# A change to a kernel

A Trainium2 kernel in Tile. Each change is traced through the code before it is run; then its result is given, and at the end why.

## The inputs

From the reference program:

~~~python
D_MODEL = 1024
BATCH = 1
SEQ = 256
DEPTH = 1
LRU_WIDTH = 1024
LRU_HEADS = 16
LRU_HEAD_DIM = LRU_WIDTH // LRU_HEADS
LRU_CONV = 4
LRU_C = 8.0
HYENA_WIDTH = 1024
HYENA_ORDER = 2
HYENA_CONV = 3
FILTER_EMB = 33
FILTER_BANDS = (FILTER_EMB - 1) // 2
FILTER_HIDDEN = 64
DECAY_FAST = 0.3
DECAY_SLOW = 1.5
DECAY_TARGET = 1e-2
N_BRANCHES = 2
IN_COLS = 2 * LRU_WIDTH + (HYENA_ORDER + 1) * HYENA_WIDTH + N_BRANCHES * D_MODEL
N_EXPERTS = 16
CAPACITY_FACTOR = 2
D_FF_EXPERT = 2 * D_MODEL
EPS = 1e-6
DEPTH_2 = 2
CHUNK = 64
N_MEM = 256
HEAD_DIM = 64
A_HEADS = 6
A_WIDTH = A_HEADS * HEAD_DIM
A_DECAY_LORA = 32
A_ICLR_LORA = 32
A_VRES_LORA = 32
A_GATE_LORA = 64
A_GN_EPS = 64e-5
A_PROJ = 3 * A_WIDTH + A_DECAY_LORA + A_ICLR_LORA + A_GATE_LORA
B_HEADS = 6
B_WIDTH = B_HEADS * HEAD_DIM
B_PREV_CHUNKS = 8
B_BAND = (B_PREV_CHUNKS + 1) * CHUNK
REL_MAX = 256
N_REL = CHUNK - 1 + REL_MAX + 1
C_GROUPS = 4
C_GROUP_DIM = 64
C_WIDTH = C_GROUPS * C_GROUP_DIM
X_HEADS = 4
def setup_inputs(seed=0):
    out = dict(first_inputs(seed))
    for name, value in second_inputs(seed + 1).items():
        if name != "x":
            out[name + "_2"] = value
    return out
def setup_inputs(seed=0):
    import zlib
    import numpy as np
    out = dict(_drawn_inputs(seed))
    spreads = {}
    factors = {'g_mix': 3.905,
     'lru_b_r': 8.0,
     'lru_b_i': 8.0,
     'conv_b_b': 8.0,
     'filt_b1': 5.806,
     'filt_b2': 2.816,
     'filt_freq': 8.0,
     'g_ffn': 3.399,
     'g_final': 4.459,
     'a_k_k_2': 8.0,
     'a_gn_b_2': 6.207,
     'b_q_gain_2': 5.756,
     'b_k_gain_2': 5.164,
     'norm_cross_2': 4.269,
     'norm_mem_2': 2.908,
     'x_q_gain_2': 4.378,
     'x_k_gain_2': 4.433}
    for name, (base, spread) in spreads.items():
        noise = np.random.default_rng([zlib.crc32(name.encode()), seed]).standard_normal(out[name].shape)
        drawn = base * np.exp(spread * noise) if base else spread * noise
        out[name] = __import__('jax').numpy.asarray(drawn.astype(out[name].dtype))
    for name, factor in factors.items():
        out[name] = (out[name] * factor).astype(out[name].dtype)
    return out
~~~

## The kernel

This version passes the check below. Parts that the changes do not touch are left out, as marked.

~~~python
import itertools
import math
from contextlib import ExitStack, contextmanager
import numpy as np
import concourse.bass as bass
import concourse.tile as tile
from concourse import mybir
from concourse.masks import make_identity
F32 = mybir.dt.float32
F32R = mybir.dt.float32r
BF16 = mybir.dt.bfloat16
AF = mybir.ActivationFunctionType
OP = mybir.AluOpType
PSUM = bass.MemoryType.PSUM
AX = mybir.AxisListType.X
P = 128
T = 256
D = 1024
KT = 8
CW = 2048
# ... lines 21 to 24 left out
def lay_A(w):
    K, N = w.shape
    return np.ascontiguousarray(
        w.reshape(K // 512, 4, 128, N // 512, 512).transpose(3, 0, 2, 1, 4)).reshape(-1, 128, CW)
# ... lines 29 to 36 left out
def filter_constants():
# ... lines 38 to 42 left out
    lo, hi = math.log(1e-2) / 1.5, math.log(1e-2) / 0.3
    deltas = np.abs(np.linspace(lo, hi, D, dtype=f32))
    decay = np.exp(-t * deltas[None, :]).astype(f32)
    return z, decay
# ... lines 47 to 53 left out
VEC1 = [("g_mix", 8), ("caw", 32), ("cab", 8), ("cbw", 72), ("cbb", 24), ("br", 16), ("bi", 16),
        ("lam", 16), ("fbias", 16), ("fb1", 1), ("fb2", 1), ("ff0", 1), ("ff1", 1), ("sgn", 1), ("g_ffn", 8),
# ... lines 56 to 97 left out
def pack(inputs):
    I = {k: np.asarray(v) for k, v in inputs.items()}
# ... lines 100 to 107 left out
    A["lru_w"] = np.ascontiguousarray(bd.transpose(1, 0, 2, 3, 4)).reshape(2, 128, CW)
    vec = {
# ... lines 110 to 115 left out
        "g_ffn": col(I["g_ffn"][0]), "g_final": col(I["g_final"]),
    }
    A["vec1"] = np.concatenate([vec[n] for n, _ in VEC1], axis=1)
    z, decay = filter_constants()
# ... lines 120 to 127 left out
    A["decay"] = np.ascontiguousarray(decay.reshape(128, 2, D))
    A["dft"] = dft_constants()
# ... lines 130 to 147 left out
    A["memT"] = np.ascontiguousarray(I["mem_2"][0].T.reshape(KT, 128, T).transpose(1, 0, 2)).reshape(128, CW)
# ... lines 149 to 166 left out
    full = np.where((ki // 64 <= qi // 64)[None, None], rel[:, :, idx], np.float32(-1e30))
# ... lines 168 to 172 left out
    for l in range(2):
        vec = {n: col(S(n)[l]) for n in ("norm_ffn1", "norm_mix", "norm_cross", "norm_mem", "norm_ffn2")}
        vec.update(mu=col(S("a_mu")[l][np.r_[1152:1280, 384:1152, 0:384]]), w0=col(S("a_w0")[l]), a0=col(S("a_a0")[l]), k_k=col(S("a_k_k")[l]),
# ... lines 176 to 181 left out
    A["w_gate"] = I["w_gate"][0].reshape(16, KT, 128, CW)
    A["w_up"] = I["w_up"][0].reshape(16, KT, 128, CW)
    A["w_down"] = np.ascontiguousarray(
        I["w_down"][0].reshape(16, 4, 4, 128, 2, 512).transpose(0, 2, 4, 3, 1, 5)).reshape(16, 4, 2, 128, CW)
    A["g_final"] = np.ascontiguousarray(np.broadcast_to(I["g_final"][None, :], (128, D)))
    return A
def run(g):
    for _ in g:
        pass
# ... lines 191 to 201 stand in the diff
        nc = s.nc
        pool = lambda n, b, **k: ctx.enter_context(tc.tile_pool(name=n, bufs=b, **k))
        s.const = pool("const", 1)
        s.ring = pool("ring", 4)
        s.spl = pool("spl", 3)
        s.sm = pool("sm", 2)
        s.t2 = pool("t2", 5)
        s.acc = pool("acc", 6, space=PSUM)
        s.tr = pool("tr", 2, space=PSUM)
        s.ident = s.const.tile([P, P], F32, name="ident")
        make_identity(nc, s.ident)
# ... lines 213 to 218 stand in the diff
        return s.t2.tile(shape, dt, name="tmp", tag="tmp")
    def bank(s, shape, name="acc"):
        return s.acc.tile(shape, F32, name=name, tag="acc")
    def trb(s, shape, name="trb"):
        return s.tr.tile(shape, F32, name=name, tag="tr")
    def load_vec(s, key, spec, pool=None):
# ... lines 225 to 229 left out
    def wload(s, ap, shape=None):
        t = s.ring.tile([P, CW], F32, name="wc", tag="ring")
# ... lines 232 to 234 left out
    def wload2(s, ap, n):
        t = s.ring.tile([P, CW], F32, name="wc", tag="ring")
        s.nc.sync.dma_start(t[:, :n], ap)
        return t[:, :n]
    def wsplit(s, w, eng=None):
        n = w.shape[1]
        h = s.spl.tile([P, 1024], F32R, name="wh")
        l = s.spl.tile([P, 1024], F32R, name="wl")
        s.nc.scalar.copy(h[:, :n], w)
# ... lines 244 to 250 left out
    def split2(s, src, h, l):
        s.nc.scalar.copy(h, src)
# ... lines 253 to 279 left out
    def rs_pow(s, ss, scale, eps, n):
        nc = s.nc
        ms = s.sm.tile([P, n], F32, name="ms", tag=f"ms{n}")
        nc.vector.tensor_scalar(ms, ss, scale, eps, op0=OP.mult, op1=OP.add)
        r = s.sm.tile([P, n], F32, name="rs", tag=f"rs{n}")
        s.powed = nc.gpsimd.tensor_tensor(r, ms, s.neghalf[:, :n], op=OP.pow)
        return r
    def to_T(s, src, g, h, l, kps=range(4)):
        nc = s.nc
        for kp in kps:
# ... lines 290 to 294 left out
            for j in range(2):
                k = 2 * kp + j
                a = nc.scalar.activation(h[:, k, :], ps[:, j, :], AF.Copy, scale=g(k))
# ... lines 298 to 300 left out
    def turn(s, g):
        s.hT = [s.late.tile([P, KT, T], F32R, name=n, tag=n) for n in ("hTh", "hTl")]
# ... lines 303 to 325 left out
    def lin_T_steps(s, ap, xT, evac, early=False):
        ps = s.bank([P, 2, T])
# ... lines 328 to 340 left out
    def braid(s, *gens):
        live = [[0, n, i, g] for i, (g, n) in enumerate(gens)]
        while live:
            e = min(live, key=lambda e: ((e[0] + 0.5) / e[1], e[2]))
            e[0] += 1
            if next(e[3], StopIteration) is StopIteration:
                live.remove(e)
    def lin_A_steps(s, aps, xT, kts, evac, cols=512):
        pss = [s.bank([P, cols], name=f"lA{t}") for t in range(2)]
        n = 0
        def halves():
# ... lines 352 to 357 left out
        for p in halves():
            h, l = [v.rearrange("p (k c) -> p k c", c=cols) for v in p]
            for i, (w, x) in enumerate(((h, xT[0]), (h, xT[1]), (l, xT[0]))):
                for kk in range(2):
                    for t in range(2):
                        s.nc.tensor.matmul(pss[t], x[:, n + kk, t * P:t * P + P], w[:, kk, :],
                                           start=n + kk + i == 0, stop=i == 2 and n + kk == kts - 1)
# ... lines 365 to 372 left out
        with s.tc.tile_pool(name="phmix", bufs=1) as s.sl:
# ... lines 374 to 376 left out
    def mixer(s):
        nc, A, vec = s.nc, s.A, s.nc.vector
        V, VS = s.V1 = s.load_vec("vec1", VEC1, s.sl)
        first = s.slot("X", "first", [P, 1472])
        fs, hid1, hid = first[:, 0:448], first[:64, 448:704], first[:, 704:960]
        dfwd = first[:, 960:1472].rearrange("p (i c) -> p i c", c=P)
        nc.scalar.dma_start(fs, A["filt_small"])
        for b in range(2):
# ... lines 385 to 396 stand in the diff
            a, k = s.tmp([n, T]), s.tmp([n, T])
            vec.tensor_scalar(a, ps[:n, :], b, f, op0=OP.add, op1=OP.mult)
            yield
            magic = 1.5 * 2.0 ** 23
            eng.tensor_scalar(k, a, float(1.0 / (2 * math.pi)), magic, op0=OP.mult, op1=OP.add)
            eng.tensor_scalar(k, k, -magic, None, op0=OP.add)
# ... lines 403 to 417 left out
        hn = s.slot("z", "hn", [P, 2, D])
        r = s.rstd_halves(s.x)
        next(sir1)
        for b in range(2):
            cs = slice(512 * b, 512 * b + 512)
            first = [nc.scalar.activation(hn[:, 0, cs], s.x[:, 0, cs], AF.Copy, scale=r[:, 0:1]),
                     vec.tensor_scalar(hn[:, 1, cs], s.x[:, 1, cs], r[:, 1:2], None, op0=OP.mult), s.powed]
        hT = (s.slot("hTh", "hTh", [P, KT, T], F32R), s.slot("hTl", "hTl", [P, KT, T], F32R))
        with after(first):
            next(sir1)
# ... lines 428 to 430 left out
            nc.sync.dma_start(dfwd, A["dft"][:, 0:4])
            nc.sync.dma_start(dft, A["dft"][:, 4:8])
        with after(first):
# ... lines 434 to 443 left out
            dr = [s.sl.tile([P, 4, P], F32R, name=f"dft{i}") for i in range(2)]
            s.split2(dfwd, *dr)
        def halves(q, xh, xl, out):
            pe, po = s.bank([P, 512]), s.bank([P, 512])
# ... lines 448 to 452 left out
            nc.scalar.copy(t, two)
            vec.tensor_tensor(out(0), one, t, op=OP.add)
            vec.tensor_tensor(out(1), one, t, op=OP.subtract)
        def spectrum(n, K, *sds):
            w3 = s.wload2(A["filt_w3"][n], 1024)
            if n == 0:
                nc.sync.dma_start(decay, A["decay"])
            w3h, w3l = s.wsplit(w3)
            def taps(q, b):
                cs = slice(512 * b, 512 * b + 512)
                sd = s.slot(sds[b], "sd", [P, 2, 2, 512], F32R)
                for rr in range(2):
                    ps = s.bank([P, 512])
                    s.mm3(ps, [v[:, rr, :] for v in hr[q]], (w3h[:, cs], w3l[:, cs]), True, True)
                    t = s.tmp([P, 512])
                    vec.tensor_tensor(t, ps, decay[:, rr, cs], op=OP.mult)
                    s.split2(t, sd[:, 0, rr, :], sd[:, 1, rr, :])
                return lambda: halves(q, sd[:, 0], sd[:, 1], lambda f: K[q][:, f, cs])
# ... lines 471 to 480 left out
        def conv(dst, taps, wname, ch0, b):
            nt = 24 if wname == "cbw" else 8
            def evac(ps):
                for c in range(2):
                    y, ch = dst[:, c, :], ch0 + c
                    for sh, i in taps:
                        if sh == 0:
                            nc.scalar.activation(y, ps[:, c, :], AF.Identity, bias=V(b, ch),
                                                 scale=V(wname, nt * i + ch))
                    for sh, i in taps:
# ... lines 491 to 494 left out
                        elif sh > 0:
# ... lines 496 to 503 left out
        def table(dst, src, fn):
            with after(lasts):
                i = nc.scalar.activation(dst, src, fn)
            return i
        def lru(d, xa, hA, slots, th=None):
            R, G = [s.slot(q, "lru", [P, KT, T]) for q in slots[:2]]
            lw = s.wload(A["lru_w"][d]).rearrange("p (g t c) -> p g t c", g=2, t=8)
            for j in range(4):
                for g, dst, bn in ((0, R, "br"), (1, G, "bi")):
                    ps = s.bank([P, 2, T])
                    for c in range(2):
                        nc.tensor.matmul(ps[:, c, :], lw[:, g, 2 * j + c, :], xa[:, 2 * j + c, :], start=True, stop=True)
# ... lines 516 to 518 left out
                nc.gpsimd.tensor_tensor(pair(G, j), pair(G, j), pair(xa, j), op=OP.mult)
                yield
            th = s.slot(slots[2], "lru", [P, KT, T]) if th is None else th
            for k in range(8):
                lasts.append(nc.scalar.activation(th[:, k, :], R[:, k, :], AF.Tanh, scale=sp[:, 8 * d + k:8 * d + k + 1]))
# ... lines 524 to 526 left out
            for k in range(8):
                with after(lasts):
                    exps.append(nc.scalar.activation(R[:, k, :], R[:, k, :], AF.Exp,
                                                     scale=sp2[:, 8 * d + k:8 * d + k + 1]))
# ... lines 531 to 533 left out
            st = 0 if d == 0 else T - 1
            Ms = [s.tmp([P, 2, T]) for _ in range(4)]
            for j, M in enumerate(Ms):
                vec.scalar_tensor_tensor(M, pair(R, j), 1.0, pair(th, j), op0=OP.add, op1=OP.mult)
                with after(exps):
                    lasts.append(nc.scalar.activation(pair(th, j), pair(th, j), AF.Sqrt))
            yield
            for j, M in enumerate(Ms):
                vec.tensor_scalar(M, M, -1.0, 1.0, op0=OP.mult, op1=OP.add)
                vec.scalar_tensor_tensor(pair(th, j), pair(R, j), 1.0, pair(th, j), op0=OP.add, op1=OP.mult)
                nc.gpsimd.memset(pair(th, j)[:, :, st:st + 1], 1.0)
                vec.tensor_tensor(pair(G, j), pair(G, j), pair(th, j), op=OP.mult)
                for k in (2 * j, 2 * j + 1):
                    if d == 0:
                        vec.tensor_tensor_scan(hA[:, k, :], M[:, k % 2, :], G[:, k, :], 0.0, op0=OP.mult, op1=OP.add)
# ... lines 549 to 551 left out
                if d == 1:
                    nc.gpsimd.tensor_tensor(pair(hA, j), pair(hA, j), pair(th, j), op=OP.add)
                yield
        def forward(z, K, us, sds):
            def turn(b):
                sd = s.slot(sds[b], "sd", [P, 2, 2, 512], F32R)
                for rr in range(2):
# ... lines 559 to 561 left out
                    nc.scalar.copy(sd[:, 0, rr, :], ps)
                    vec.tensor_tensor(sd[:, 1, rr, :], ps, sd[:, 0, rr, :].bitcast(F32), op=OP.subtract)
                return sd
            sd = turn(0)
            yield
            for b in range(2):
                cs = slice(512 * b, 512 * b + 512)
                U = s.slot(us, "U", [P, 4, 512])
                for q in range(2):
                    halves(q, sd[:, 0], sd[:, 1], lambda f: U[:, 2 * q + f, :])
                    yield
                if b == 0:
                    sd = turn(1)
                    yield
                Y = []
                for f in range(2):
                    ur, ui, kr, ki = U[:, f, :], U[:, 2 + f, :], K[0][:, f, cs], K[1][:, f, cs]
# ... lines 579 to 593 left out
        def backward(n, j, z, K, xg):
            ps = s.bank([P, 2, 2, P])
            for c in range(2):
                ks = slice((2 * j + c) * P, (2 * j + c + 1) * P)
                for rr in range(2):
                    for q in range(2):
                        nc.tensor.matmul(ps[:, c, rr, :], K[q][:, rr, ks], dft[:, 2 * q + rr, :],
# ... lines 601 to 610 left out
        K = [s.slot(f"K{q}", f"K{q}", [P, 2, D]) for q in range(2)]
        z = s.slot("z", "z", [P, KT, T])
        with after(first):
            lam = VS("lam")
            e, q1, q2, pl, sp, sp2 = [s.sm.tile([P, 16], F32, name=f"sv{i}", bufs=1) for i in range(6)]
            vec.scalar_tensor_tensor(e, lam, -1.0, lam, op0=OP.mult, op1=OP.max)
            with after(sins):
                nc.scalar.activation(e, e, AF.Exp, scale=-1.0)
# ... lines 619 to 623 left out
            for kk in (15, 13, 11, 9, 7, 5, 3, 1):
                nc.gpsimd.tensor_tensor(pl, pl, q2, op=OP.mult)
                nc.gpsimd.tensor_scalar(pl, pl, 1.0 / kk, None, op0=OP.add)
# ... lines 627 to 631 left out
            def zx():
                yield from proj([chunk(4 + j) for j in range(4)], hT,
                                lambda j: conv(pair(z, j), tapb, "cbw", 2 * j, "cbb"))
                yield from proj([chunk(j) for j in range(4)], hT,
                                lambda j: conv(pair(xa, j), tapa, "caw", 2 * j, "cab"))
            xa = s.slot("xa", "xa", [P, KT, T])
            zx = zx()
            for _ in range(LEAD):
                next(zx)
            s.braid((zx, 16 - LEAD), (spectrum(0, K, "sd", "L1"), 5))
        hA = s.slot("hA", "hA", [P, KT, T])
        scan0 = lru(0, xa, hA, ("L0", "L1"), hA)
        xg = s.slot("X", "xg", [P, KT, T])
# ... lines 645 to 647 left out
        def scan_a():
            for _ in range(8):
                next(scan0)
                yield
        s.braid((forward(z, K, "U", ("sd", "sd")), 12), (scan_a(), 8), (gate_in(0, xg), 8))
# ... lines 653 to 658 left out
        xg1 = s.slot("U", "xg", [P, KT, T])
        s.braid((back(0, xg), 4), (scan0, 5), (gate_in(1, xg1), 8))
        xg = xg1
        ga = s.slot("X", "ga", [P, KT, T])
        def gates(dst, c0, fn):
            return proj([chunk(c0 + j) for j in range(4)], hT,
                        lambda j: lambda ps: gts.append(table(pair(dst, j), ps, fn)))
        gts = []
        def gates_a():
            yield from gates(ga, 20, AF.Sigmoid)
            lasts.extend(gts)
        scan1 = lru(1, xa, hA, ("L0", "L1", "K1"))
        def scan_b():
            for _ in range(6):
                next(scan1)
                yield
        s.braid((gates_a(), 8), (scan_b(), 6))
        ha = (s.slot("sd", "hAh", [P, KT, T], F32R), s.slot("xa", "hAl", [P, KT, T], F32R))
        def gate_a(j):
            def evac(ps):
                g = s.tmp([P, 2, T])
                gts.append(table(g, ps, AF.Gelu_apprx_tanh))
                vec.tensor_tensor(pair(hA, j), pair(hA, j), g, op=OP.mult)
                s.split2(pair(hA, j), pair(ha[0], j), pair(ha[1], j))
            return evac
        gate_a = proj([chunk(16 + j) for j in range(4)], hT, gate_a)
        for g in (scan1, scan1, gate_a, scan1, scan1) + (gate_a, gate_a, scan1) * 3:
            next(g, None)
        run(gate_a)
        K = [s.slot(f"K{q}", f"K{q}", [P, 2, D]) for q in range(2)]
        m = s.slot("hA", "m", [P, KT, T])
        s.braid((proj([("w_a_out", j) for j in range(4)], ha,
                      lambda j: lambda ps: vec.tensor_tensor(pair(m, j), ps, pair(ga, j), op=OP.mult)), 8),
                (spectrum(1, K, "L0", "L1"), 5))
        gb = s.slot("X", "gb", [P, KT, T])
        lasts[:] = gts
        gate_b = gates(gb, 24, AF.Sigmoid)
        def most():
            for _ in range(6):
                next(gate_b)
                yield
        s.braid((forward(z, K, "decay", ("L0", "L1")), 12), (most(), 6))
        zz = (s.slot("sd", "zh", [P, KT, T], F32R), s.slot("xa", "zl", [P, KT, T], F32R))
        s.braid((gate_b, 2), (back(1, xg, zz), 4))
        mm = (s.slot("K0", "mh", [P, KT, T], F32R), s.slot("K1", "ml", [P, KT, T], F32R))
# ... lines 704 to 711 left out
        def w_o(b):
            def evac(t, ps):
                xv = s.x[:, t, 512 * b:512 * b + 512]
                vec.tensor_tensor(xv, xv, ps, op=OP.add)
            return s.lin_A_steps(None, mm, 8, evac)
        run(w_o(0))
# ... lines 718 to 728 stand in the diff
        s.gw = s.slot("hsd11", "gw", [P, KT, 16], tag="hsd11")
        nc.gpsimd.tensor_tensor(s.gw, wr, s.V1[1]("g_ffn").unsqueeze(2).to_broadcast([P, KT, 16]), op=OP.mult)
# ... lines 731 to 737 stand in the diff
            ps = s.trb([P, 2, T])
            for j in range(2):
                k = 2 * kp + j
                for t in range(2):
                    nc.tensor.transpose(ps[:, j, t * P:(t + 1) * P], s.x[:, t, k * P:(k + 1) * P], s.ident)
            nc.scalar.copy(s.xT[:, 2 * kp, :], ps[:, 0, :])
            nc.vector.tensor_copy(s.xT[:, 2 * kp + 1, :], ps[:, 1, :])
        for k in range(4 * b, 4 * b + 4):
            nc.tensor.matmul(s.logits, s.gw[:, k, :], s.xT[:, k, :], start=k == 0, stop=k == KT - 1)
    def moe(s):
# ... lines 748 to 761 stand in the diff
            for c in range(2):
                nc.sync.dma_start(ts[c], ap[:, 1024 * c:1024 * c + 1024])
            return lambda j: ts[j // 2][:, 512 * (j % 2):512 * (j % 2) + 512]
        iota = s.slot("hsd00", "iota", [P, C], tag="hsd00")
        nc.gpsimd.iota(iota, pattern=[[1, C]], base=1, channel_multiplier=0,
# ... lines 767 to 775 stand in the diff
            nc.tensor.transpose(pl[:, t, :], lg[:, t * P:(t + 1) * P], s.ident[:E, :E])
        mx = s.sm.tile([P, 2], F32, name="mx", bufs=1)
        nc.vector.tensor_reduce(mx, pl, axis=AX, op=OP.max, negate=True)
        nc.vector.tensor_tensor(mx, mx, r, op=OP.mult)
        aff = s.slot("hsd01", "aff", [P, 2, E], tag="hsd01")
        sm = s.sm.tile([P, 2], F32, name="smx", bufs=1)
        for t in range(2):
            nc.scalar.activation(aff[:, t, :], pl[:, t, :], AF.Exp, scale=r[:, t:t + 1], bias=mx[:, t:t + 1],
# ... lines 784 to 787 left out
        pa = s.trb([E, T])
        for t in range(2):
            nc.tensor.transpose(pa[:, t * P:(t + 1) * P], aff[:, t, :], s.ident)
        at = s.slot("hsd10", "affT", [E, T], tag="hsd10")
        nc.scalar.copy(at, pa)
        wk = s.tmp([E, T])
        m8 = s.sm.tile([E, 8], F32, name="m8", bufs=1)
# ... lines 795 to 799 left out
        gt, eq, cum = s.tmp([E, T]), s.tmp([E, T]), s.tmp([E, T])
        cnt = s.sm.tile([E, 1], F32, name="cnt", bufs=1)
        nc.vector.tensor_scalar(gt, at, thr, 0.0, op0=OP.is_gt, op1=OP.add, accum_out=cnt)
        nc.vector.tensor_scalar(eq, at, thr, None, op0=OP.is_equal)
        ones = s.slot("hsd11", "ones16", [E, T], tag="hsd11")
        nc.gpsimd.memset(ones, 1.0)
        nc.vector.tensor_tensor_scan(cum, ones, eq, cnt, op0=OP.mult, op1=OP.add)
        nc.vector.scalar_tensor_tensor(eq, cum, float(C), eq, op0=OP.is_le, op1=OP.mult)
        nc.vector.tensor_tensor_scan(cum, gt, eq, 0.0, op0=OP.add, op1=OP.add)
        nc.vector.tensor_tensor(gt, gt, eq, op=OP.add)
        nc.vector.tensor_tensor(cum, cum, gt, op=OP.mult)
        pslot = s.trb([P, 2, E])
        for t in range(2):
# ... lines 813 to 834 stand in the diff
        for e in range(E):
            es = slice(e % 4 * C, (e % 4 + 1) * C)
            pg, pu = s.bank([P, 512]), s.bank([P, 512])
            for k in range(KT):
# ... lines 839 to 848 stand in the diff
                nc.gpsimd.tensor_copy(rep, wt[:, t, e, :].unsqueeze(1).to_broadcast([P, 4, C]))
                nc.tensor.transpose(pp[:, t * P:(t + 1) * P], rep.rearrange("p j c -> p (j c)"), s.ident)
# ... lines 851 to 857 stand in the diff
            ph = s.trb([P, 4, P])
            for t in range(4):
                nc.tensor.transpose(ph[:, t, :], h[:, t * P:(t + 1) * P], s.ident)
            ht = s.tmp([P, 4, P])
            nc.vector.tensor_copy(ht, ph)
            py = [s.bank([P, 512]), s.bank([P, 512])]
            for b in range(2):
                for t in range(4):
                    c = wload(A["w_down"][e, t, b])
                    for j in range(4):
                        nc.tensor.matmul(py[b][32 * j:32 * j + 32, :], ht[:, t, 32 * j:32 * j + 32], c(j),
                                         start=t == 0, stop=t == 3)
            for b in range(2):
                cs = slice(512 * b, 512 * b + 512)
                ye = s.tmp([P, 512])
                nc.scalar.copy(ye, py[b])
                for t in range(2):
                    ps = s.bank([P, 512])
                    nc.tensor.matmul(ps, sc[:, t * P:(t + 1) * P], ye, start=True, stop=True)
                    nc.vector.tensor_tensor(s.x[:, t, cs], s.x[:, t, cs], ps, op=OP.add)
    def ffn(s, l, which, then, first=False):
        nc, A = s.nc, s.A
        with s.tc.tile_pool(name=f"ph{which}{l}", bufs=1) as ph:
# ... lines 881 to 883 left out
            def finish(f0, n, hs):
                for a in range(0, n, 2):
# ... lines 886 to 891 left out
                    nc.scalar.copy(hid[0][:, f:f + 2, :], ps)
                    nc.vector.tensor_tensor(hid[1][:, f:f + 2, :], ps, hid[0][:, f:f + 2, :].bitcast(F32),
                                            op=OP.subtract)
            for i in range(5):
                g = {}
                hs = {}
                def ev_gate(t, ps):
                    g[t] = s.tmp([P, 512])
                    nc.scalar.activation(g[t], ps, AF.Silu, scale=r[:, t:t + 1])
# ... lines 901 to 904 left out
                if i == 0:
                    next(gate)
                    next(gate)
                    r = s.rstd_halves(s.x)
                    if first:
# ... lines 910 to 914 left out
                        nc.scalar.activation(s.x[:, 0, :], s.x[:, 0, :], AF.Copy, scale=r1[:, 0:1])
# ... lines 916 to 924 left out
            def ev_last(t, ps):
                hs[t] = s.tmp([P, 256])
                nc.scalar.activation(hs[t], ps[:, 0:256], AF.Silu, scale=r[:, t:t + 1])
# ... lines 928 to 938 left out
    def lead(s, steps, n, then):
        for _ in range(n):
            next(steps)
        if then:
            turn = s.turn(then)
            next(turn)
# ... lines 945 to 951 left out
    def weave(s, lead, fill, n, *gens):
        gens = list(gens)
        while gens:
            for g in list(gens) if lead <= 0 else gens[:1]:
                if next(g, StopIteration) is StopIteration:
                    gens.remove(g)
            lead -= 1
            for _ in range(n):
                next(fill, None)
    def mix_(s, l):
        nc, A, ph, vec, C2 = s.nc, s.A, s.ph, s.nc.vector, s.C2
        V, VS = s.V2[l]
# ... lines 964 to 971 left out
        om = s.sm.tile([P, 10], F32, name="om", bufs=1)
        vec.tensor_scalar(om, VS("mu"), -1.0, 1.0, op0=OP.mult, op1=OP.add)
        X, Kk, Vv, R = pa[:, 0], pa[:, 1:4], pa[:, 4:7], pa[:, 7:10]
        def feat(j):
            def evac(ps):
                raw = s.tmp([P, 2, T])
                vec.tensor_tensor(raw, ps, rsb2, op=OP.mult)
                for c in range(2):
                    i = 2 * j + c
                    y = pa[:, i, :]
                    nc.scalar.activation(y, raw[:, c, :], AF.Copy, scale=om[:, i:i + 1])
# ... lines 983 to 986 left out
        next(first)
        r = s.rstd_halves(s.x)
        pb = s.trb([P, T])
        for t in range(2):
            nc.tensor.transpose(pb[:, t * P:(t + 1) * P], r[:, t:t + 1].to_broadcast([P, P]), s.ident)
        rsb = ph.tile([P, T], F32, name="rsb")
        nc.scalar.copy(rsb, pb)
        rsb2 = rsb.unsqueeze(1).to_broadcast([P, 2, T])
# ... lines 995 to 1011 left out
        def ev_qk(i):
            def evac(t, ps):
                nc.scalar.activation(qkn[:, i, t, :], ps, AF.Copy, scale=r[:, t:t + 1])
                sq = s.tmp([P, 384])
                nc.scalar.activation(sq, ps, AF.Square, scale=r[:, t:t + 1])
                vec.tensor_reduce(ss[:, i, t, :], sq.rearrange("p (h d) -> p h d", h=6), axis=AX, op=OP.add)
                vec.tensor_scalar(qms[:, i, t, :], ss[:, i, t, :], 1.0 / 64, 1e-6, op0=OP.mult, op1=OP.add)
                nc.gpsimd.tensor_tensor(qrs[:, i, t, :], qms[:, i, t, :], s.neghalf[:, :6], op=OP.pow)
            return evac
        def ev_v(t, ps):
            nc.scalar.activation(v3[:, t, :], ps, AF.Copy, scale=r[:, t:t + 1])
        qkv = itertools.chain(*[s.lin_A_steps([qk[2 * i], qk[2 * i + 1]], hT, 8, f, cols=384)
                                for i, f in enumerate((ev_qk(0), ev_qk(1), ev_v))])
        def early(i):
            for _ in range(EARLY[i]):
                next(qkv)
# ... lines 1028 to 1051 left out
        nc.gpsimd.tensor_tensor(rs[:, :, 0:6], ms, s.neghalf[:, :12].rearrange("p (a b) -> p a b", a=2), op=OP.pow)
# ... lines 1053 to 1065 left out
        nc.scalar.copy(rsT, pt)
        if l == 0:
            vec.tensor_copy(s.vfirst, Vv)
        else:
# ... lines 1070 to 1076 left out
            nc.scalar.copy(vd, ps)
# ... lines 1078 to 1096 left out
        nc.scalar.activation(flat(e1), flat(cl), AF.Exp)
        nc.scalar.activation(flat(e3), flat(e3), AF.Exp)
        nc.scalar.activation(flat(e2), flat(cl), AF.Exp, scale=-1.0)
        for p in range(2):
            hp = slice(64 * p, 64 * p + 64)
            vec.scalar_tensor_tensor(AR[hp, :, :, p, 0, :], ch(kn)[hp], -1.0, ch(e3)[hp], op0=OP.mult, op1=OP.mult)
            nc.gpsimd.tensor_tensor(AR[hp, :, :, p, 1, :], ch(R)[hp], ch(e1)[hp], op=OP.mult)
        nc.gpsimd.tensor_tensor(flat(a), flat(kn), flat(a), op=OP.mult)
        rk = [s.tmp([P, T]) for q in range(3)]
        for q in range(3):
            vec.scalar_tensor_tensor(rk[q], R[:, q, :], V("r_k", q), Kk[:, q, :], op0=OP.mult, op1=OP.mult)
# ... lines 1108 to 1110 left out
        for t in range(2):
# ... lines 1112 to 1115 left out
            nc.scalar.copy(UV[0:64, 2 * t], pv[0:64])
# ... lines 1117 to 1131 left out
        for _ in range(8 - sum(EARLY)):
            next(qkv)
        BKt = ph.tile([P, 3, 4, P], F32, name="BKt")
        for q in range(3):
# ... lines 1136 to 1138 left out
            nc.scalar.copy(BKt[:, q], ps)
        O = ph.tile([P, 6, 4, P], F32, name="Om", tag="O")
        for q in range(3):
            for cp in range(2):
                ps = s.bank([P, 2, 2, P])
# ... lines 1144 to 1147 left out
                vec.tensor_tensor(O[:, 2 * q:2 * q + 2, 2 * cp:2 * cp + 2, :].rearrange("p h c n -> p c h n"), ps,
                                  C2("mask").unsqueeze(1).unsqueeze(1).to_broadcast([P, 2, 2, P]), op=OP.mult)
        run(qkv)
        s.mem_parts(l)
        yh, yl = [s.late.tile([P, KT, T], F32R, name=n, tag=n) for n in ("hTh", "hTl")]
        ps = s.bank([P, 2, T])
        for ti in range(2):
            nc.tensor.matmul(ps[:, ti, :], pool_w[:, ti, :], pooled[:, ti, :], start=True, stop=True)
        for ti in range(2):
            nc.scalar.activation(yh[:, ti, :], ps[:, ti, :], AF.Copy, scale=V("pscale", ti))
# ... lines 1158 to 1164 left out
        for n in s.chunks(ph, V, O, UV, W64, akv, AR, BKt, eC, bn, g, yh, yl):
            for _ in range(n):
                next(fill)
        next(fill, None)
        run(rest)
    def w_out(s, l, yh, yl):
        nc = s.nc
        wo = s.A["w_out_2"][l]
        pss = [[s.bank([P, 512]) for t in range(2)] for b in range(2)]
        def part(w, a):
            return [v.rearrange("p (k c) -> p k c", c=512) for v in s.wsplit(w[:, 1024 * a:1024 * a + 1024])]
        def mms(b, hl, kk, n):
            for t in range(2):
                sl = slice(t * P, (t + 1) * P)
                s.mm3(pss[b][t], (yh[:, n, sl], yl[:, n, sl]), (hl[0][:, kk, :], hl[1][:, kk, :]), n == 0, n == 7)
        ws = [s.wload(wo[2 * b]) for b in range(2)]
        for a in range(2):
            for b in range(2):
                hl = part(ws[b], a)
                for kk in range(2):
                    mms(b, hl, kk, 2 * a + kk)
# ... lines 1186 to 1193 left out
        for b in range(2):
            hl = part(ws[b], 1)
            for kk in range(2):
                mms(b, hl, kk, 6 + kk)
# ... lines 1198 to 1200 left out
    def inverse(s, ph, O, UV, W64, akv):
        nc, vec, C2 = s.nc, s.nc.vector, s.C2
        ck = lambda gi, cp: 2 * cp + (1 if gi < 2 else 0)
        G = 6
# ... lines 1205 to 1208 left out
        for gi in range(4):
# ... lines 1210 to 1212 left out
            (nc.scalar.copy if gi % 2 else vec.tensor_copy)(dst, o)
        def prod(lhs, rhs):
            ps = s.bank([P, G, 32])
# ... lines 1216 to 1222 left out
        i32 = C2("i32").unsqueeze(1).to_broadcast([P, G, 32])
        lev = lambda i, n: C2("lev")[:, 32 * i:32 * i + 32].unsqueeze(1).to_broadcast([P, n, 32])
# ... lines 1225 to 1230 left out
        for cp in range(2):
            pk = s.bank([P, 6, 64])
# ... lines 1233 to 1236 left out
            nc.scalar.copy(akv[:, cp], pk)
            yield
        for i in range(1, 5):
            for j in range(2):
# ... lines 1241 to 1244 left out
                nc.scalar.copy(Z32[j], pz)
# ... lines 1246 to 1251 left out
        pz = s.bank([P, 12, 32])
# ... lines 1253 to 1258 left out
        for b in range(2):
            r0, r1 = slice(64 * b, 64 * b + 32), slice(64 * b + 32, 64 * b + 64)
            for j in range(2):
                it = slice(G * j, G * j + G)
                nc.scalar.copy(Z32[j][r1], pz[r1, it])
                nc.scalar.copy(W64[r0, it, 1 - b, 0:32], W32[j][r0])
                vec.tensor_copy(W64[r1, it, 1 - b, 32:64], W32[j][r1])
        yield
        pw = s.bank([P, 12, 32])
# ... lines 1268 to 1276 left out
    def chunks(s, ph, V, O, UV, W64, akv, AR, BKt, eC, bn, g, yh, yl):
# ... lines 1278 to 1282 left out
        for c in range(4):
# ... lines 1284 to 1300 left out
            py = s.bank([P, 6, 64])
            pm = s.bank([P, 3, 64])
# ... lines 1303 to 1316 left out
            nc.scalar.copy(y[yb, c // 2], py[yb])
            if c % 2:
# ... lines 1319 to 1322 left out
                vec.tensor_tensor(yt, yt, mean.unsqueeze(2).to_broadcast([P, 6, 64]), op=OP.subtract)
# ... lines 1324 to 1328 left out
                vec.tensor_tensor(yt, yt, rs.unsqueeze(2).to_broadcast([P, 6, 64]), op=OP.mult)
            yield 0 if c < 3 else 2
        for q in range(3):
# ... lines 1332 to 1336 left out
            nc.scalar.activation(o, ps, AF.Identity, bias=V("gn_b", q), scale=V("gn_g", q))
# ... lines 1338 to 1340 left out
    def attention(s, ph, l, qkn, rs, v3, yh, yl):
# ... lines 1342 to 1346 left out
        for t in range(2):
            for i, gn, f in ((0, "qg", 0.125), (1, "kg", 1.0)):
                ts = slice(t * P, (t + 1) * P)
                b = qkn[:, i, t, :].rearrange("p (h d) -> p h d", h=6)
                vec.tensor_tensor(b, b, rs[:, i, t, :].unsqueeze(2).to_broadcast([P, 6, 64]), op=OP.mult)
# ... lines 1352 to 1359 left out
        for t in range(2):
# ... lines 1361 to 1364 left out
            for hs in ((0, 2, 4), (1, 3, 5)) if t == 0 else ((0, 2), (1, 3), (4,), (5,)):
                sel = slice(hs[0], hs[-1] + 1, 2)
                ps = s.bank([P, len(hs), nk])
# ... lines 1368 to 1373 left out
                for h in hs:
                    nc.scalar.activation(S[:, h, :], S[:, h, :], AF.Exp, bias=mx[:, h:h + 1], accum_out=sm[:, h:h + 1])
                yield
            sums.append(sm)
        for t in range(2):
# ... lines 1379 to 1384 left out
            for kt in range(t + 1):
                for h0 in (0, 3):
# ... lines 1387 to 1389 left out
                    nc.scalar.copy(PT[:, kt, h0:h0 + 3, :], ps)
                yield
            ps = s.bank([P, 3, P])
# ... lines 1393 to 1398 left out
            nc.scalar.copy(yh[:, 2:5, ts], ps)
            vec.tensor_tensor(yl[:, 2:5, ts], ps, yh[:, 2:5, ts].bitcast(F32), op=OP.subtract)
            yield
    def pooling(s, ph, u):
# ... lines 1403 to 1407 left out
        al, hi = slice(0, P), slice(64, P)
        two = slice(0, 2)
        add(s1, u, 1, al, two)
        add(s2, s1, 2, hi, 0)
        add(s2, s1, 2, al, 1)
        add(s1, s2, 4, al, 1)
        add(s2, s1, 8, hi, 1)
        inv = s.C2("inv").rearrange("p (k t) -> p k t", k=2)
        lo = slice(0, 64)
        for pr, src in ((lo, s1), (hi, s2)):
# ... lines 1418 to 1424 left out
    def mem_parts(s, l):
        nc, V = s.nc, s.V2[l][0]
        h, lo = [s.ring.tile([P, KT, T], F32R, name="mT", tag="ring") for _ in range(2)]
        for k in range(KT):
# ... lines 1429 to 1431 left out
            nc.scalar.activation(h[:, k, :], raw[:, k % 2, :], AF.Copy, scale=V("norm_mem", k))
            nc.vector.scalar_tensor_tensor(lo[:, k, :], raw[:, k % 2, :], V("norm_mem", k), h[:, k, :].bitcast(F32),
                                           op0=OP.mult, op1=OP.subtract)
        s.mT = h, lo
    def fine(s, aps, xT, evac):
        pss = [s.bank([P, 512], name=f"lA{t}") for t in range(2)]
        for n in range(0, KT, 2):
            if n % 4 == 0:
                w = s.wload(aps[n // 4])
            h, l = [v.rearrange("p (k c) -> p k c", c=512) for v in s.wsplit(w[:, 512 * n % CW:512 * n % CW + 1024])]
            for i, (w_, x) in enumerate(((h, xT[0]), (h, xT[1]), (l, xT[0]))):
                for kk in range(2):
                    for t in range(2):
                        s.nc.tensor.matmul(pss[t], x[:, n + kk, t * P:t * P + P], w_[:, kk, :],
                                           start=n + kk + i == 0, stop=i == 2 and n + kk == KT - 1)
# ... lines 1447 to 1467 left out
    def head_evac(s, r, ss, ns):
        def evac(t, ps):
            s.nc.scalar.activation(ns[t], ps, AF.Copy, scale=r[:, t:t + 1])
            for j in range(2):
                junk = s.tmp([P, 256], BF16)
                s.nc.scalar.activation(junk, ps[:, 256 * j:256 * j + 256], AF.Square, scale=r[:, t:t + 1],
                                       accum_out=ss[:, t, j:j + 1])
        return evac
    def memory(s, l):
        w = s.A["x_wkv"][l]
        norms = []
        for b in range(3):
# ... lines 1480 to 1483 left out
            for n in norms:
                next(n)
                for _ in range(NL):
                    next(steps)
# ... lines 1488 to 1491 left out
    def values(s, l, b, dst):
        w = s.A["x_wkv"][l]
        yield from s.fine([w[4 + 2 * b], w[5 + 2 * b]], s.mT,
                          lambda t, ps: s.nc.scalar.activation(dst[:, t, :], ps, AF.Copy, scale=s.rm[:, t:t + 1]))
    def cross(s, l, then):
        nc, A, vec = s.nc, s.A, s.nc.vector
        with s.tc.tile_pool(name=f"phx{l}", bufs=1) as ph:
            V, VS = s.V2[l]
# ... lines 1500 to 1505 left out
            for b in range(2):
# ... lines 1507 to 1509 left out
                next(steps)
                if b == 0:
                    r = s.rstd_halves(s.x)
                for n in norms:
                    next(steps)
# ... lines 1515 to 1519 left out
            next(n)
            for _ in range(3):
                next(fill)
# ... lines 1523 to 1525 left out
            for t in range(2):
# ... lines 1527 to 1530 left out
                for hh in range(2):
                    ps = s.bank([P, 2, T])
# ... lines 1533 to 1618 left out
~~~

## The check

Each version is built for the chip and then run in the instruction-level simulator with its race detector on. The run must end, and the outputs must be finite and agree with the reference within bounds. A version can fail by a data race, a semaphore race, a deadlock, NaN or inf, wrong values, a read of memory that it has not written, or a refusal by the build. The simulator fills memory that was never written with NaN and refuses most reads of bytes that still belong to an earlier tile. Tile gives a tile its slot at its first write; tiles of one tag take their slots in the order in which the code first writes them, while other ready work may be reordered; a deadlock over slots is found when the kernel is built. The race detector takes semaphore waits and drains, with what follows from them, as order. Queue order serves between TensorE's matmuls and transposes, except in the row-tile case below; on another engine it does not order a compute instruction's write after an earlier compute instruction's read, whatever the distance. It also counts as data races, when nothing orders them, two engines on one PSUM bank and 32-partition quadrant, reads included; two matmuls from different row tiles of one tiling mode into one bank and quadrant; and two Pool instructions in which different Q7 cores both read or both write the same 16 partitions, the cores being counted from each operand's start partition. A wait on an engine's compute instruction covers its earlier compute instructions. Most reads of SBUF or PSUM bytes last written under another tensor's name are refused, padding included.

## Change 1, to the kernel above

~~~diff
--- before.py
+++ after.py
@@ -191,11 +191,10 @@
 AHEAD = 2
 LEAD = 5
 POOLED = [*range(1, 8), 13, 15, *range(20, 28)]
-RING2 = ["hTh", "hTl", "L0", "L1", "decay", "U", "z", "xa", "R", None, None, None, None, "sd"]
+RING2 = ["hTh", "hTl", "L0", "L1", "decay", "U", "z", "xa", "R", *["ring"] * 4, "hA", *["spl"] * 3, "sd"]
 NF = 3
 NL = 6
 EARLY = [0, 0, 0, 1]
-RING1 = range(9, 13)
 class Net:
     def __init__(s, ctx, tc, A):
         s.tc, s.nc, s.A, s.ctx = tc, tc.nc, A, ctx
@@ -213,6 +212,12 @@
         s.neghalf = s.const.tile([P, 16], F32, name="neghalf")
         nc.gpsimd.memset(s.neghalf, -0.5)
         s.x = s.const.tile([P, 2, D], F32, name="x")
+    @contextmanager
+    def after(s, insts):
+        with ExitStack() as st:
+            for i in insts:
+                st.enter_context(s.tc.issue_after(i.ins))
+            yield
     def slot(s, i, name, shape, dt=F32, tag=None):
         return s.sl.tile(shape, dt, name=name, tag=tag or f"s{i}")
     def tmp(s, shape, dt=F32):
@@ -385,12 +390,7 @@
             nc.sync.dma_start(s.x[:, :, 512 * b:512 * b + 512], A["x"][:, :, 512 * b:512 * b + 512])
         dft = s.sl.tile([P, 4, P], F32, name="dft")
         decay = s.slot("decay", "decay", [P, 2, D])
-        @contextmanager
-        def after(insts):
-            with ExitStack() as st:
-                for i in insts:
-                    st.enter_context(s.tc.issue_after(i.ins))
-                yield
+        after = s.after
         def siren(lhsT, rhs, n, b, f, o, eng):
             ps = s.trb([P, T])
             nc.tensor.matmul(ps[:n, :], lhsT, rhs, start=True, stop=True)
@@ -718,11 +718,11 @@
         last = w_o(1)
         for _ in range(3):
             next(last)
-        s.router_start()
+        s.router_start(gts)
         s.router_half(0)
         run(last)
         s.router_half(1)
-    def router_start(s):
+    def router_start(s, tables):
         nc = s.nc
         wr = s.slot("hsd10", "wr", [P, KT, 16], tag="hsd10")
         nc.scalar.dma_start(wr, s.A["w_router"])
@@ -731,7 +731,8 @@
         s.xT = s.slot("sd", "xT", [P, KT, T])
         s.logits = s.bank([16, T])
         warm = s.sm.tile([1, 1], F32, name="warm", bufs=1)
-        nc.scalar.activation(warm, s.neghalf[0:1, 0:1], AF.Exp)
+        with s.after(tables):
+            nc.scalar.activation(warm, s.neghalf[0:1, 0:1], AF.Exp)
     def router_half(s, b):
         nc = s.nc
         for kp in (2 * b, 2 * b + 1):
@@ -748,14 +749,13 @@
         nc, A = s.nc, s.A
         E, C = 16, 32
         loads = itertools.count()
-        s.spare = False
         V, VS = s.V1
         def wload(ap):
-            i = next(loads) % 17 if s.spare else -1
-            if i < 14:
-                t = s.ring.tile([P, CW], F32, name="wc", tag="ring") if i in RING1 else \
-                    s.slot(RING2[i] if s.spare else "hA", "wc", [P, CW])
-                s.spare = True
+            i = next(loads)
+            n = len(RING2)
+            where = "K1" if i == n else RING2[(i - (i > n)) % n]
+            if where != "spl":
+                t = s.ring.tile([P, CW], F32, name="wc", tag="ring") if where == "ring" else s.slot(where, "wc", [P, CW])
                 nc.sync.dma_start(t, ap)
                 return lambda j: t[:, 512 * j:512 * j + 512]
             ts = [s.spl.tile([P, 1024], F32, name="wc", tag=n) for n in ("wh", "wl")]
@@ -767,9 +767,10 @@
                        allow_small_or_imprecise_dtypes=True)
         r = s.rstd_halves(s.x)
         lg = s.tmp([E, T])
-        nc.scalar.copy(lg, s.logits)
+        lgc = nc.scalar.copy(lg, s.logits)
         xs = s.slot("X", "xs", [P, 2, D])
-        nc.scalar.activation(xs[:, 0, :], s.x[:, 0, :], AF.Copy, scale=r[:, 0:1])
+        with s.after([lgc]):
+            nc.scalar.activation(xs[:, 0, :], s.x[:, 0, :], AF.Copy, scale=r[:, 0:1])
         nc.vector.tensor_scalar(xs[:, 1, :], s.x[:, 1, :], r[:, 1:2], None, op0=OP.mult)
         pl = s.trb([P, 2, E])
         for t in range(2):
@@ -813,22 +814,32 @@
             nc.tensor.transpose(pslot[:, t, :], cum[:, t * P:(t + 1) * P], s.ident[:E, :E])
         ohwt = s.slot("K0", "ohwt", [P, 2, 2, E, C])
         oh, wt = ohwt[:, 0], ohwt[:, 1]
-        for t in range(2):
-            nc.vector.tensor_tensor(oh[:, t], pslot[:, t, :].unsqueeze(2).to_broadcast([P, E, C]),
-                                    iota.unsqueeze(1).to_broadcast([P, E, C]), op=OP.is_equal)
-        xes = [s.slot(q, "xe", [P, 2, KT, 4 * C]) for q in ("K1", "hA")]
-        xe = [xes[g // 2][:, g % 2] for g in range(4)]
-        def gather(g, halves=(0, 1)):
-            for kk in halves:
-                ps = s.bank([P, 4, 4 * C])
-                for k in range(4):
-                    for t in range(2):
-                        nc.tensor.matmul(ps[:, k, :], xs[:, t, (4 * kk + k) * P:(4 * kk + k + 1) * P],
-                                         oh[:, t, 4 * g:4 * g + 4].rearrange("p e c -> p (e c)"),
-                                         start=t == 0, stop=t == 1)
-                nc.vector.tensor_tensor(xe[g][:, 4 * kk:4 * kk + 4, :], ps,
-                                        VS("g_ffn", 4 * kk, 4 * kk + 4).unsqueeze(2).to_broadcast([P, 4, 4 * C]), op=OP.mult)
-        gather(0, [0])
+        def onehot(g):
+            for t in range(2):
+                nc.vector.tensor_tensor(oh[:, t, 4 * g:4 * g + 4],
+                                        pslot[:, t, 4 * g:4 * g + 4].unsqueeze(2).to_broadcast([P, 4, C]),
+                                        iota.unsqueeze(1).to_broadcast([P, 4, C]), op=OP.is_equal)
+        onehot(0)
+        xe = {}
+        def gather(g, kk, lo, hi):
+            if (g, kk) not in xe:
+                if g == 1 and kk == 0:
+                    both = s.slot("K1", "xe", [P, 2, 2, 4, 4 * C])
+                    xe.update({(i, j): both[:, i - 1, j] for i in (1, 2) for j in range(2)})
+                elif g in (0, 3):
+                    xe[g, kk] = s.slot("", "xe", [P, 4, 4 * C], tag=("dft", "dft0")[kk])
+            n = hi - lo
+            ps = s.bank([P, 4, n * C])
+            for k in range(4):
+                for t in range(2):
+                    nc.tensor.matmul(ps[:, k, :], xs[:, t, (4 * kk + k) * P:(4 * kk + k + 1) * P],
+                                     oh[:, t, 4 * g + lo:4 * g + hi].rearrange("p e c -> p (e c)"),
+                                     start=t == 0, stop=t == 1)
+            nc.vector.tensor_tensor(xe[g, kk][:, :, lo * C:hi * C], ps,
+                                    VS("g_ffn", 4 * kk, 4 * kk + 4).unsqueeze(2).to_broadcast([P, 4, n * C]), op=OP.mult)
+        gather(0, 0, 0, 1)
+        for g in range(1, 4):
+            onehot(g)
         for t in range(2):
             nc.gpsimd.tensor_tensor(wt[:, t], oh[:, t], aff[:, t, :].unsqueeze(2).to_broadcast([P, E, C]),
                                     op=OP.mult)
@@ -839,10 +850,13 @@
                 for w, ps in (("w_gate", pg), ("w_up", pu)):
                     c = wload(A[w][e, k])
                     for j in range(4):
-                        nc.tensor.matmul(ps[32 * j:32 * j + 32, :], xe[e // 4][:, k, es],
+                        nc.tensor.matmul(ps[32 * j:32 * j + 32, :], xe[e // 4, k // 4][:, k % 4, es],
                                          c(j), start=k == 0, stop=k == KT - 1)
-                if k == 3 and e == 0:
-                    gather(0, [1])
+                if e == 0 and k == 3:
+                    gather(0, 1, 0, 1)
+            if e == 0:
+                for kk in range(2):
+                    gather(0, kk, 1, 4)
             pp = s.trb([P, T])
             for t in range(2):
                 rep = s.tmp([P, 4, C])
@@ -851,7 +865,8 @@
             sc = s.tmp([P, T])
             nc.scalar.copy(sc, pp)
             if e % 4 == 0 and e < 12:
-                gather(e // 4 + 1)
+                for kk in range(2):
+                    gather(e // 4 + 1, kk, 0, 4)
             h = s.tmp([P, 512])
             nc.scalar.activation(h, pg, AF.Silu)
             nc.vector.tensor_tensor(h, h, pu, op=OP.mult)
~~~

### Trace

1. Hunks in order.
 - `RING2` becomes 18 entries: nine slot names, four "ring", "hA", three "spl", "sd". `RING1` goes.
 - `after` moves from `mixer` to a method of `Net`.
 - `mixer` takes `after = s.after`.
 - `router_start(gts)` passes the table activations, and the `warm` Exp is issued after them.
 - `wload` in `moe` picks its slot by the load count alone, and one load goes to "K1".
 - `lg`'s copy is named `lgc`, and the first `xs` activation is issued after it.
 - `oh` is built per group. `xe` moves to tags "dft"/"dft0" (groups 0 and 3) and "K1" (groups 1 and 2). `gather` takes a column range.
 - The expert loop reads `xe[e // 4, k // 4][:, k % 4, es]` and calls the narrower gathers.
 - The later gathers run for both halves `kk`.

2. `after`. The method enters `s.tc.issue_after(i.ins)` for each instruction, as the local function did, with `s.tc` set in `__init__`. In `mixer`, `after = s.after` comes before `with after(first)`. Behaviour is unchanged.

3. `warm` after `gts`. Is `gts` in scope, and can its edges form a cycle? It is defined as `gts = []` in the mixer before `gates_a`, and filled by `table(...)`, whose instruction is an ACTIVATE. `router_start(gts)` comes after `w_o(1)` has begun, so every element was traced earlier. The edges run from earlier ScalarE instructions to a later one and do not point backward. `warm` reads `s.neghalf`, which has been set by memset. Nothing fails here.

4. `lgc`. `nc.scalar.copy(lg, s.logits)` returns an instruction with `.ins`, as other returned activations are used. The `xs` activation is traced after it on ScalarE. The edge is forward and harmless.

5. Slot choice in `wload`. n = 9 + 4 + 1 + 3 + 1 = 18. Trips by hand:
 - i = 0 gives "hTh", i = 8 "R", i = 9..12 "ring", i = 13 "hA", i = 14..16 "spl", i = 17 "sd".
 - i = 18 gives "K1".
 - i = 19 gives (19 − 1) % 18 = 0, "hTh". i = 36 gives 35 % 18 = 17, "sd".
 - The last load, i = 16·24 − 1 = 383, gives 382 % 18 = 4, "decay".

 No index leaves the list. The spl tiles are F32 [P, 1024] under "wh" and "wl", as before. The tile under "ring" keeps its shape.

6. `oh` per group. `onehot(0)` writes `oh[:, :, 0:4]` before `gather(0, 0, 0, 1)` reads column block 0. Groups 1 to 3 are written before `wt` reads all of `oh[:, t]` and before the later gathers. One input of the op is in PSUM (`pslot`) and one in SBUF (`iota`), which is legal for VectorE. All of `oh` is written before use.

7. `gather` shapes. For lo, hi = 0, 1, n = 1 and `ps` is [P, 4, 32]; `xe[0, kk][:, :, 0:32]` matches. For 1, 4, n = 3: [P, 4, 96] is 1536 bytes, within one 2 KiB bank. For 0, 4 it is exactly 2048 bytes. Each k runs t = 0 with start and t = 1 without it, back to back, so one k's start clears only bits whose accumulation has ended; the Trainium skill's PSUM page gives clearing of bits, not data. The sums stand.

8. Are the read columns written? Expert 0 reads `es` = 0:32. Half 0 is gathered before the loop. Half 1 is gathered at k == 3 and first read at k == 4. Columns 32:128 are gathered after the k loop of e = 0 and read from e = 1. Group 3 makes a second tile under "dft"/"dft0" at e = 8, after group 0's last reads at e = 3. These dependencies move forward.

9. Tag "K1", where a weight tile and an `xe` tile now share one slot of a pool with `bufs=1`. Which is written first? Loads at e = 0: the k loop makes 8 × 2 = 16, i = 0..15. Next, still at e = 0, come `pp`, `sc`, then `if e % 4 == 0 and e < 12: for kk in range(2): gather(e // 4 + 1, kk, 0, 4)`. `gather(1, 0, 0, 4)` creates `both = s.slot("K1", "xe", [P, 2, 2, 4, 4 * C])` and writes `xe[1, 0]`. Only afterwards come the eight `wload(A["w_down"][e, t, b])`: i = 16 (t0, b0) spl, i = 17 (t0, b1) "sd", i = 18 (t1, b0) "K1". So the `xe` tile takes the K1 slot before load 18 asks for it.

10. Could load 18's DMA go ahead of the `xe` write because it is ready earlier? Tiles of one tag are first written in code order, so `both` goes first and load 18 must wait for its release.

11. When is `both` released? It holds groups 1 and 2. Group 2's halves are written by `gather(2, …)` at e = 4, and their last reads are the gate/up matmuls of e = 8..11, `xe[2, k // 4]`. The release depends on all accessors, so load 18 waits for matmuls of expert 11.

12. Can expert 11's matmuls run without load 18? Expert 0's `py[0]` accumulates t = 0..3 in one bank; its t = 1 term reads load 18's tile. Then `nc.scalar.copy(ye, py[b])`, then `ps = s.bank([P, 512])` first written by `nc.tensor.matmul(ps, sc…, ye…)`. That bank has tag "acc". The `pg` and `pu` banks of e = 1 have the same tag and come later in code, so they cannot be first written before expert 0's `ps`. Chain: load 18 → `py[0]` → `ye` → `ps` → `pg`/`pu` of e = 1, … e = 11 → release of `both` → load 18. The cycle is closed on every schedule; spare banks among the six do not help, since the order within the tag holds.

13. Could the count be off because loads occur earlier? `loads` is made inside `moe`, and the printed expert loop holds the only visible calls; at least three unseen calls before it would be needed to bring load 18 before the gather. The missing lines between the softmax and the top-k are few and no printed name comes from such a load. The old form put its single extra load at "hA" first, before `xe` for group 2 was written there, so its order ran the other way.

14. Remaining places. "hA" is no longer used by `xe`, so loads at i = 13, 32, … only follow one another. "sd" holds `xT`, whose last reader is `router_half(1)`, before the loads need it. "dft" and "dft0" are 2 KiB tiles whose readers in the convolutions precede. The missing lines do not alter these.

15. Weighing. The table edges, column ranges and slot indices close. The K1 order does not: the third `w_down` load of expert 0 waits for a tile that lives until expert 11, and expert 11 waits on expert 0. No value is computed wrongly before that. The forecast is a slot deadlock, found when the kernel is built.

Verdict before the run: it deadlocks (chance of passing: 4 in 100).

### Result

The version deadlocked.

~~~text
DeadlockException: Deadlock detected!
Tile om_13666 (needed by I-13667, InstTensorScalarPtr from kernel.py::988) is waiting for a slot of tag 'om' (without tag= or offset=, a tile's tag is its name) of pool 'sm' (bufs=1); all of that tag's slots are held by om_8175.
Tile wc_3795 (needed by I-3796, InstDMACopy from kernel.py::759) is waiting for a slot of tag 'sK1' of pool 'phmix' (bufs=1); all of that tag's slots are held by xe_3748.
Tile wc_3933 (needed by I-3934, InstDMACopy from kernel.py::759) is waiting for a slot of tag 'shTh' of pool 'phmix' (bufs=1); all of that tag's slots are held by wc_3801.
Tile wc_3984 (needed by I-3985, InstDMACopy from kernel.py::759) is waiting for a slot of tag 'sU' of pool 'phmix' (bufs=1); all of that tag's slots are held by wc_3849.
Tile wc_3990 (needed by I-3991, InstDMACopy from kernel.py::759) is waiting for a slot of tag 'sz' of pool 'phmix' (bufs=1); all of that tag's slots are held by wc_3855.
Tile wc_3996 (needed by I-3997, InstDMACopy from kernel.py::759) is waiting for a slot of tag 'sxa' of pool 'phmix' (bufs=1); all of that tag's slots are held by wc_3861.
Tile wc_4002 (needed by I-4003, InstDMACopy from kernel.py::759) is waiting for a slot of tag 'sR' of pool 'phmix' (bufs=1); all of that tag's slots are held by wc_3867.
Tile wc_4008 (needed by I-4009, InstDMACopy from kernel.py::759) is waiting for a slot of tag 'ring' of pool 'ring' (bufs=4); all of that tag's slots are held by wc_3873, wc_3879, wc_3885, wc_3891.
Tile wc_4050 (needed by I-4051, InstDMACopy from kernel.py::759) is waiting for a slot of tag 'shA' of pool 'phmix' (bufs=1); all of that tag's slots are held by wc_3897.
Tile wc_4056 (needed by I-4058, InstDMACopy from kernel.py::763) is waiting for a slot of tag 'wh' of pool 'spl' (bufs=3); all of that tag's slots are held by wc_3903, wc_3911, wc_3919.
[cut]
~~~

## Trying a fix

Steps 9 to 12 found it: wc_3795 is load 18, waiting for tag sK1 under xe_3748, which is `both`; the waits behind it follow. The repair must place the "K1" load before `gather(1, 0, 0, 4)`: load 14 does, keeping the extra slot.

~~~diff
--- before.py
+++ after.py
@@ -754,5 +754,5 @@
             i = next(loads)
             n = len(RING2)
-            where = "K1" if i == n else RING2[(i - (i > n)) % n]
+            where = "K1" if i == 14 else RING2[(i - (i > 14)) % n]
             if where != "spl":
                 t = s.ring.tile([P, CW], F32, name="wc", tag="ring") if where == "ring" else s.slot(where, "wc", [P, CW])
~~~

Load 14 is expert 0's `w_gate` at k = 7, so its tile takes K1 first and is released by matmuls that precede `gather(1, 0, 0, 4)`. Loads 15 to 17 go to "spl", 18 to "sd", 19 to "hTh" as before. K1 must be free of `ml` by then; its printed readers, the `w_o` matmuls, come before `moe`. The remaining risk is a second fault behind the build's refusal, such as in the reuse of "dft" and "dft0". Chance of passing: 88 in 100.

The patched version passed the check.

The run bears out load 14: with it the version builds and passes every part of the check; the patched version was not run on a chip. The patch cures the fault and keeps the extra slot. It gives up "K1" as the place of load 18, which now goes to "sd", and `both` waits for load 14's matmuls. By the code's order, any load from 0 to 15 could take "K1" instead. The try's "must place" is too strict: a load from 280 on, the first after expert 11's gate and up matmuls, could also take "K1", since every use of `both` comes before it. None of these other places was run.

## Why change 1 failed

The rule that decides is the given one: tiles of one tag are first written in code order, so on a single-buffer tag a later tile waits for every use of the earlier one. If one of those uses depends on the later tile, no order can be built. Before the change no load named "K1", so the long-lived `xe` tile there had no load behind it.

On a chip. The build stops while the instructions are being ordered, so no program exists and nothing reaches a chip.

The trace in hindsight. Steps 9 to 12 decided it, and the message names the same pair.

Step 9 is false in "i = 17 (t0, b1)" and "i = 18 (t1, b0)": b is the outer loop, so 17 is (t1, b0) and 18 is (t2, b0).

Step 12 repeats it in "its t = 1 term reads load 18's tile"; the t = 2 term does.

Step 14's "only follow one another" is false for i = 13: that load follows `m` in slot "hA".

Step 13 partly rested on left-out lines; the result settles its doubt about unseen loads, since the `xe` tile did hold the slot first.

To carry over. When a change puts a load and a long-lived tile on one single-buffer tag, count the load's index to its place in the code and see which of the two is first written; then check whether any use of that one depends on the other.
